# A change to a kernel

A Trainium2 kernel in Tile. Each change is traced through the code before it is run; then its result is given, and at the end why.

## The inputs

From the reference program:

~~~python
D_MODEL = 1024
BATCH = 1
SEQ = 256
DEPTH = 2
N_MIXERS = 2
N_ATTN_LAYERS = (DEPTH + 1) // 2
N_SSM_LAYERS = DEPTH // 2
HEAD_DIM = 64
N_HEADS = D_MODEL // (2 * HEAD_DIM)
Q_BLOCK = 128
REL_BUCKETS = 32
REL_MAX_DIST = 128
GROUP_CH = 16
GROUPS = D_MODEL // GROUP_CH
SSM_STATE = 64
SSM_CHUNK = 128
D_FF = 2816
FFN_RESIDUAL = 0.5
PLE_DIM = 256
N_NORMS = 8
RMS_EPS = 1e-6
NEG_INF = -1e30
kernel_name = "hybrid_diffattn_s5_macaron_trunk"
~~~

The reference program's inputs, by name, type and shape:

~~~text
x: float32 [1, 256, 1024]
p: float32 [2, 1, 256, 256]
norm_g: float32 [2, 8, 1024]
ffn_w_in: float32 [2, 2, 1024, 5632]
ffn_w_out: float32 [2, 2, 2816, 1024]
attn_w_qkv: float32 [1, 1024, 3072]
attn_w_o: float32 [1, 1024, 1024]
attn_lam: float32 [1, 4, 64]
attn_subln_g: float32 [1, 128]
rel_bias: float32 [32, 16]
ssm_lam_re: float32 [1, 64, 64]
ssm_lam_im: float32 [1, 64, 64]
ssm_log_dt: float32 [1, 64]
ssm_b_re: float32 [1, 64, 64, 16]
ssm_b_im: float32 [1, 64, 64, 16]
ssm_c_re: float32 [1, 64, 16, 64]
ssm_c_im: float32 [1, 64, 16, 64]
ssm_d: float32 [1, 1024]
ssm_w_glu: float32 [1, 1024, 2048]
ssm_b_glu: float32 [1, 2048]
ple_w_proj: float32 [2, 256, 1024]
ple_w_gate: float32 [2, 1024, 1024]
~~~

## The kernel

This version passes the check below. Parts that the changes do not touch are left out, as marked.

~~~python
import math
from contextlib import ExitStack, nullcontext
import concourse.bass as bass
import concourse.tile as tile
from concourse import mybir
from concourse.masks import make_identity
from concourse._compat import with_exitstack
F32 = mybir.dt.float32
F32R = mybir.dt.float32r
BF16 = mybir.dt.bfloat16
AF = mybir.ActivationFunctionType
ALU = mybir.AluOpType
AX = mybir.AxisListType
P = 128
D = 1024
KT = D // P
FF = 2816
FT = FF // P
NB = 9
OPT = {'a2h': 0,
 'at': {'attn': [3, 1], 'f00': [3, 2], 'f01': [6, 2], 'f11': [3, 2], 'glu': [3, 2], 'ple0': [4, 2]},
 'banks': {'000': 1, '001': 0, '020': 2, '021': 1, '140': 1, '141': 1, '160': 2, '161': 1},
# ... lines 23 to 36 left out
 'pt2': [1, 2],
# ... lines 38 to 47 left out
 'wait2': {},
 'xpr': [[1, 2, 3], []]}
LAG = 5
PJ_AT = OPT.get("pj", 6)
QKV_ORDER = [tuple(a) for a in OPT.get("order", [(0, 0), (1, 0), (0, 1), (1, 1), (2, 0), (2, 1)])]
LAG = OPT.get("lag", LAG)
EPS = 1e-6
NEG_INF = -1e30
MAGIC = 1.5 * 2.0 ** 23
TWO_PI = (6.28125, 0.0019350051879882812, 3.019916050561733e-07)
LN2 = (0.693145751953125, 1.4286068203094172e-06)
PRE_OFFSET = [800] * 7 + [0]
ACC = 4
SSM_OFFSET = OPT.get("ssm", 300)
HEAD_OFFSET = 300
STAGES = [("ffn", 0, 0), ("attn",), ("ffn", 0, 1), ("ple", 0),
          ("ffn", 1, 0), ("ssm",), ("ffn", 1, 1), ("ple", 1)]
TABLE_EVERY = OPT.get("every", 3)
LAMBDA_INIT = 0.8 - 0.6 * math.exp(0.0)
def bucket_ranges(n_buckets=32, max_dist=128, n=256):
    exact = n_buckets // 2
    of = []
    for d in range(n):
        if d < exact:
            of.append(d)
        else:
            large = exact + int(math.log(d / exact) / math.log(max_dist / exact) * (n_buckets - exact))
            of.append(min(large, n_buckets - 1))
    return [(of.index(b), n - of[::-1].index(b)) for b in range(n_buckets)]
class Weights:
    def __init__(self, nc, raw_pool, split_pool, specs):
        self.nc, self.raw_pool, self.split_pool = nc, raw_pool, split_pool
        self.specs, self.tiles, self.next = specs, {}, 0
        self.order = nullcontext
        self.limit = len(specs)
        self.hold = (nullcontext, nullcontext)
        self.on_pool = set()
        self.pending = []
        self.split_limit = len(specs)
        self.raws = 3
    def advance(self, upto, force=-1):
        nc = self.nc
        self.flush(force)
        while self.next < min(upto, len(self.specs), self.limit) and len(self.pending) < self.raws:
# ... lines 92 to 94 left out
            if shape is None:
                pair = [self.split_pool.tile([P, 1024], F32, tag=tag, name=f"{tag}{n}") for tag in ("hi", "lo")]
# ... lines 97 to 101 left out
            raw = self.raw_pool.tile([P, 1024], F32, tag="raw", name=f"raw{n}")
# ... lines 103 to 109 left out
    def flush(self, force):
        nc = self.nc
        while self.pending and self.pending[0][0] < max(self.split_limit, force + 1):
            n, raw = self.pending.pop(0)
            hi = self.split_pool.tile([P, 1024], F32R, tag="hi", name=f"hi{n}")
            lo = self.split_pool.tile([P, 1024], F32R, tag="lo", name=f"lo{n}")
            with self.hold[0]():
                nc.scalar.copy(hi, raw)
            with self.hold[1]():
                (nc.gpsimd if n in self.on_pool else nc.vector).tensor_tensor(lo, raw, hi.bitcast(F32), ALU.subtract)
            self.tiles[n] = (hi, lo)
NAMES = ["x", "p", "norm_g", "ffn_w_in", "ffn_w_out", "attn_w_qkv", "attn_w_o", "attn_lam", "attn_subln_g", "rel_bias",
# ... lines 122 to 124 left out
def trunk(ctx, tc, x, p, norm_g, ffn_w_in, ffn_w_out, attn_w_qkv, attn_w_o, attn_lam, attn_subln_g,
# ... lines 126 to 129 left out
    const = ctx.enter_context(tc.tile_pool(name="const", bufs=1))
    raw_pool = ctx.enter_context(tc.tile_pool(name="raw", bufs=3))
    split_pool = ctx.enter_context(tc.tile_pool(name="split", bufs=NB))
    act_pool = ctx.enter_context(tc.tile_pool(name="act", bufs=1))
    big_pool = ctx.enter_context(tc.tile_pool(name="big", bufs=1))
    work = ctx.enter_context(tc.tile_pool(name="work", bufs=2))
    small = ctx.enter_context(tc.tile_pool(name="small", bufs=4))
    dram = ctx.enter_context(tc.tile_pool(name="dram", bufs=1, space=bass.MemoryType.DRAM))
    ps_acc = ctx.enter_context(tc.tile_pool(name="ps_acc", bufs=ACC, space=bass.MemoryType.PSUM))
    ps_tr = ctx.enter_context(tc.tile_pool(name="ps_tr", bufs=2, space=bass.MemoryType.PSUM))
    ps_extra = {}
    def extra_banks(name):
        if "cm" in ps_extra:
            ps_extra["cm"].__exit__(None, None, None)
        ps_extra["cm"] = tc.tile_pool(name=name, bufs=1, space=bass.MemoryType.PSUM)
        ps_extra["pool"] = ps_extra["cm"].__enter__()
    def bank(tag, name):
        return ps_extra["pool"].tile([P, 512], F32, tag=tag, name=name)
    extra_banks("ps_attn")
    attn_pool_cm = tc.tile_pool(name="attn", bufs=2)
    ident = const.tile([P, P], F32, name="ident")
    make_identity(nc, ident)
    neg_half = const.tile([P, 8], F32, name="neg_half")
    nc.gpsimd.memset(neg_half, -0.5)
    xs = []
    for b in range(2):
        xb = const.tile([P, D], F32, name=f"x{b}")
# ... lines 157 to 159 left out
    g_nat = work.tile([P, P], F32, tag="gnat", name="g_nat", bufs=1)
    nc.scalar.dma_start(g_nat, norm_g.rearrange("i n (k c) -> (i n k) c", c=P))
    g_ps = ps_tr.tile([P, 512], F32, tag="tr", name="g_ps")
    nc.tensor.transpose(g_ps[:, :P], g_nat, ident)
    gT = const.tile([P, P], F32, name="gT")
    nc.vector.tensor_copy(gT, g_ps[:, :P])
    def gcol(i, n, k):
        j = (i * 8 + n) * KT + k
        return gT[:, j:j + 1]
    specs = []
    def unit(src, *shape):
        specs.append((src, shape))
        return len(specs) - 1
    def pair(a, b):
        specs.append(((a, b), None))
        return len(specs) - 1
# ... lines 176 to 188 left out
    def ple_units(i):
        return [unit(ple_w_gate[i, k * P:(k + 1) * P, :], 1024) for k in range(KT)]
    pp_d = dram.tile([2, 2, P, 512], F32, name="pp_d")
    def proj_units(i):
        return [unit(ple_w_proj[i, k * P:(k + 1) * P, :], 1024) for k in range(2)]
    def attn_units():
        qkv = []
        for n, (part, grp) in enumerate(QKV_ORDER):
            if n == PJ_AT:
                pj = proj_units(0)
            col = part * D + grp * 512
            qkv.append([unit(attn_w_qkv[0, kp * 256:(kp + 1) * 256, col:col + 512].rearrange(
                "(k p) n -> p k n", p=P), 2, 512) for kp in range(4)])
        if PJ_AT > 5:
            pj = proj_units(0)
        return qkv, pj, [unit(attn_w_o[0, k * P:(k + 1) * P, :], 1024) for k in range(KT)]
    if any(st[0] == "ssm" for st in stages):
        v_d = dram.tile([8, P, 1024], F32, name="v_d")
        o_d = dram.tile([8, P, 2, 512], F32, name="o_d")
        m_d = dram.tile([16, 64, 15, 16], F32, name="m_d")
        u_d = dram.tile([2, 2, P, 512], F32, name="u_d")
        t_d = dram.tile([P, 8, 1024], F32, name="t_d")
    def ssm_units():
        pj = proj_units(1)
        vs = [pair(v_d[2 * pr], v_d[2 * pr + 1]) for pr in range(2, 4)]
        tos = [pair(t_d[:, gp], o_d[gp].rearrange("p e x -> p (e x)")) for gp in range(8)]
        glu = []
        for c in range(2):
            for part in (1, 0):
                col = part * D + c * 512
                glu.append([unit(ssm_w_glu[0, kp * 256:(kp + 1) * 256, col:col + 512].rearrange(
                    "(k p) n -> p k n", p=P), 2, 512) for kp in range(4)])
        return pj, vs, tos, glu
# ... lines 222 to 231 left out
    W = Weights(nc, raw_pool, split_pool, specs)
# ... lines 233 to 236 left out
    def flat(u):
        return [u] if isinstance(u, int) else [a for e in u for a in flat(e)]
# ... lines 239 to 243 left out
    def take(b, n):
        W.advance(min(used[1] + NB, n + NB), n)
        used[b] = n + 1 if b == 1 else used[b]
        if b == 1:
            used[1] = n
        return W.tiles[n]
    marks = {}
    def after_transposes(b, key, left):
        at, step = OPT["at"].get(key, (0, 1))
        n = (at - left) // step + 1 if at else 0
        if b == 0 or n <= 0 or not marks.get(0):
            return nullcontext()
        return tc.issue_after(marks[0][min(2 * n, KT) - 1])
    def mm3(out_ap, st_hi, st_lo, w_hi, w_lo, start, stop):
        nc.tensor.matmul(out_ap, st_hi, w_hi, start=start, stop=False)
        nc.tensor.matmul(out_ap, st_hi, w_lo, start=False, stop=False)
        nc.tensor.matmul(out_ap, st_lo, w_hi, start=False, stop=stop)
    def urgent(key, which):
        return tc.high_priority(offset=100) if key in OPT[which] else nullcontext()
    def rsqrt_of(parts, eps, name):
        v = small.tile([P, 1], F32, tag="rs_v", name=f"v_{name}")
        if len(parts) == 2:
            nc.gpsimd.tensor_scalar(v, parts[0], parts[1], eps, ALU.add, ALU.add)
        else:
            nc.gpsimd.tensor_scalar(v, parts[0], eps, None, ALU.add)
        r = small.tile([P, 1], F32, tag="rs_r", name=f"r_{name}")
        nc.gpsimd.tensor_tensor(r, v, neg_half[:, 0:1], ALU.pow)
        return r
    def split_T(psum, hi, lo, scale):
        return (nc.scalar.activation(hi, psum, AF.Copy, scale=scale).ins,
                nc.vector.scalar_tensor_tensor(lo, psum, scale, hi.bitcast(F32), ALU.mult, ALU.subtract).ins)
    def split_plain(psum, hi, lo):
        nc.scalar.copy(hi, psum)
        nc.vector.tensor_tensor(lo, psum, hi.bitcast(F32), ALU.subtract)
    def pre_norm(b, i, n):
        xb = xs[b]
        hi = act_pool.tile([P, KT, P], F32R, tag=f"xT_hi{b}", name=f"xThi{i}{n}{b}")
        lo = act_pool.tile([P, KT, P], F32R, tag=f"xT_lo{b}", name=f"xTlo{i}{n}{b}")
        extra = OPT["banks"].get(f"{i}{n}{b}", 0)
        pts = [bank(f"a{j}", f"xT_ps{i}{n}{b}{j + 2}") for j in range(2)] if extra else []
        if extra < 2:
            pts = [ps_tr.tile([P, 512], F32, tag="tr", name=f"xT_ps{i}{n}{b}{j}") for j in range(2)] + pts
# ... lines 286 to 298 left out
        junk = work.tile([P, D], BF16, tag="sg", name=f"junk{i}{n}{b}")
        ss = small.tile([P, 1], F32, tag="ss", name=f"ss{i}{n}{b}")
# ... lines 301 to 304 left out
    def load_gain(i, n):
        t = work.tile([P, D], F32, tag="gain", name=f"gain{i}{n}", bufs=1)
        with W.order():
            nc.sync.dma_start(t, norm_g[i, n:n + 1, :].broadcast_to([P, D]))
        return t
    def post_norm(b, halves, gain, factor, name):
        xb = xs[b]
        parts = []
        junk = act_pool.tile([P, D], BF16, tag=f"xT_hi{b}", name=f"junk{name}")
        yg = act_pool.tile([P, D], F32, tag=f"xT_lo{b}", name=f"yg{name}")
        for j, h in enumerate(halves):
            s = small.tile([P, 1], F32, tag="ssp", name=f"ss{name}{j}")
# ... lines 317 to 331 left out
    def gain_for(i, n):
        if (i, n) not in gains:
            gains[(i, n)] = load_gain(i, n)
        return gains[(i, n)]
    def two_halves(b, accs, hi, lo, units, key):
        tail = OPT["tail"].get(key, 1)
        for k in range(len(units)):
# ... lines 339 to 349 left out
    def ffn(b, i, f, up, down):
        n = 0 if f == 0 else 4
        nm = f"{i}{f}{b}"
        with urgent(f"f{i}{f}", "first"):
            hi, lo, r = pre_norm(b, i, n)
        hT_hi = big_pool.tile([P, FT, P], F32R, tag=f"hT_hi{b}", name=f"hThi{nm}")
        hT_lo = big_pool.tile([P, FT, P], F32R, tag=f"hT_lo{b}", name=f"hTlo{nm}")
        for c in range(6):
            if c < 5:
                accs = []
                for part in range(2):
                    acc = ps_acc.tile([P, 512], F32, tag="acc", name=f"up{nm}{c}{part}")
# ... lines 362 to 372 left out
            else:
                acc = ps_acc.tile([P, 512], F32, tag="acc", name=f"up{nm}{c}")
# ... lines 375 to 383 left out
            sg = work.tile([P, 512], F32, tag="sg", name=f"sg{nm}{c}")
            nc.scalar.activation(sg[:, :w], gp, AF.Silu, scale=r)
            h = work.tile([P, 512], F32, tag="h", name=f"h{nm}{c}")
            nc.vector.scalar_tensor_tensor(h[:, :w], up_, r, sg[:, :w], ALU.mult, ALU.mult)
            pt = ps_tr.tile([P, 512], F32, tag="tr", name=f"hT_ps{nm}{c}")
# ... lines 389 to 394 left out
        accs = [ps_acc.tile([P, 512], F32, tag="acc", name=f"dn{nm}{j}") for j in range(2)]
# ... lines 396 to 398 left out
    def proj(b, i, proj_units):
        nm = f"proj{i}{b}"
        p_nat = work.tile([P, 256], F32, tag="h", name=f"pn{nm}")
        nc.scalar.dma_start(p_nat, p[i, 0, b * P:(b + 1) * P, :])
        pT_hi = act_pool.tile([P, 2, P], F32R, tag="pT_hi", name=f"pThi{nm}", bufs=1)
        pT_lo = act_pool.tile([P, 2, P], F32R, tag="pT_lo", name=f"pTlo{nm}", bufs=1)
        pt = ps_tr.tile([P, 512], F32, tag="tr", name=f"pT_ps{nm}")
# ... lines 406 to 408 left out
        pp = [ps_acc.tile([P, 512], F32, tag="acc", name=f"pp{nm}{j}") for j in range(2)]
# ... lines 410 to 415 left out
        for j in range(2):
            t = (ssm["pool"].tile([P, 512], F32, tag=f"pp{b}{j}", name=f"ppo{nm}{j}") if i else
                 work.tile([P, 512], F32, tag="h", name=f"ppo{nm}{j}"))
# ... lines 419 to 424 left out
    def ple(b, i, gate_units):
        nm = f"ple{i}{b}"
# ... lines 427 to 429 left out
        gt = [ps_acc.tile([P, 512], F32, tag="acc", name=f"gt{nm}{j}") for j in range(2)]
# ... lines 431 to 441 left out
        for j in range(2):
            sg = work.tile([P, 512], F32, tag="sg", name=f"sig{nm}{j}")
            nc.scalar.activation(sg, gt[j], AF.Sigmoid, scale=r)
            m = work.tile([P, 512], F32, tag="h", name=f"m{nm}{j}")
# ... lines 446 to 451 left out
    if any(st[0] == "attn" for st in stages):
# ... lines 453 to 455 left out
        qz = [attn_pool.tile([P, 4, 2, P], F32, tag=f"qz{b}", name=f"qz{b}", bufs=1) for b in range(2)]
# ... lines 457 to 459 left out
        rb_nat = work.tile([P, P], F32, tag="gnat", name="rb_nat", bufs=1)
# ... lines 461 to 464 left out
        rbT = const.tile([16, 32], F32, name="rbT")
        nc.vector.tensor_copy(rbT, rb_ps[0:16, 0:32])
        tab = work.tile([16, 384], F32, tag="sg", name="tab")
# ... lines 468 to 470 left out
        tab_d = dram.tile([16, 384], F32, name="tab_d")
        nc.gpsimd.dma_start(tab_d, tab)
        lam_b = work.tile([P, 4, 64], F32, tag="h", name="lam_b")
        nc.sync.dma_start(lam_b, attn_lam.rearrange("o a d -> o (a d)").broadcast_to([P, 256]).rearrange(
            "p (a d) -> p a d", a=4))
        lam_pr = work.tile([P, 2, 64], F32, tag="sg", name="lam_pr")
        for j in range(2):
            nc.vector.tensor_tensor(lam_pr[:, j], lam_b[:, 2 * j], lam_b[:, 2 * j + 1], ALU.mult)
        lam_s = const.tile([P, 2], F32, name="lam_s")
        nc.vector.tensor_reduce(lam_s, lam_pr, AX.X, ALU.add)
        lam_e = const.tile([P, 2], F32, name="lam_e")
        nc.scalar.activation(lam_e, lam_s, AF.Exp)
        neg_lam = const.tile([P, 1], F32, name="neg_lam")
        nc.vector.scalar_tensor_tensor(neg_lam, lam_e[:, 1:2], -LAMBDA_INIT, lam_e[:, 0:1], ALU.add, ALU.subtract)
        sub_g = const.tile([P, 1], F32, name="sub_g")
# ... lines 486 to 489 left out
    def attn_shared():
        if not shared:
            flat = [big_pool.tile([P, FT * P], F32, tag=f"hT_{nm}", name=f"attn_{nm}") for nm in ("hi0", "lo0")]
            shared["kT"] = flat[0][:, :2048].rearrange("p (h k) -> p h k", h=8)
            shared["v"] = flat[1][:, :2048].rearrange("p (t c) -> p t c", t=2)
            shared["oT"] = []
            for nm in ("hi1", "lo1"):
                t = big_pool.tile([P, 2, KT, P], F32R, tag=f"hT_{nm}", name=f"oT_{nm}")
                shared["oT"].append((t[:, 0], t[:, 1]))
            more = attn_pool.tile([P, 6, 256], F32, tag="at", name="at", bufs=1)
            shared["at"] = [t[:, 2048 + 256 * j:2304 + 256 * j] for t in flat for j in range(3)] + [more[:, j] for j in range(6)]
        return shared["kT"], shared["v"], shared["oT"]
    def weights_of(b, h):
        return shared["at"][h] if b else shared["at"][8 + h // 2][:, (h % 2) * P:(h % 2) * P + P]
    def scores(b, h):
        kT = shared["kT"]
        nk = P * (b + 1)
        nm = f"{h}_{b}"
        bias = attn_pool.tile([P, 2, 256], F32, tag="bias", name=f"bias{nm}", bufs=3)
# ... lines 509 to 515 left out
        s = attn_pool.tile([P, 2, 256], F32, tag="s", name=f"s{nm}", bufs=3)
        sv = s[:, :, 0:nk]
        nc.vector.tensor_tensor(sv, spv, bias[:, :, 0:nk], ALU.add)
        mx = small.tile([P, 2], F32, tag="mx", name=f"mx{nm}")
        nc.vector.tensor_reduce(mx, sv, AX.X, ALU.max, negate=True)
        z = small.tile([P, 2], F32, tag="z", name=f"z{nm}")
        for m in range(2):
            nc.scalar.activation(s[:, m, 0:nk], s[:, m, 0:nk], AF.Exp, bias=mx[:, m:m + 1], accum_out=z[:, m:m + 1])
        rz = small.tile([P, 2], F32, tag="rz", name=f"rz{nm}")
        nc.vector.reciprocal(rz, z)
        c1 = small.tile([P, 1], F32, tag="c1", name=f"c1{nm}")
        nc.vector.tensor_tensor(c1, rz[:, 1:2], neg_lam, ALU.mult)
        at = weights_of(b, h)
        nc.vector.tensor_scalar(at, s[:, 0, 0:nk], rz[:, 0:1], None, ALU.mult)
        nc.vector.scalar_tensor_tensor(at, s[:, 1, 0:nk], c1, at, ALU.mult, ALU.add)
    def attend(b, h, on):
        nk = P * (b + 1)
        nm = f"{h}_{b}"
        at = weights_of(b, h)
# ... lines 535 to 537 left out
        aT = attn_pool.tile([P, 256], F32, tag="aT", name=f"aT{nm}")
# ... lines 539 to 543 left out
    def attention(b, qkv_units, pj_units, o_units):
        nm = f"at{b}"
# ... lines 546 to 548 left out
        r8 = small.tile([P, 1], F32, tag="r8", name=f"r8{nm}")
# ... lines 550 to 552 left out
        def normed(grp, on):
            ss = small.tile([P, 4], F32, tag="ss4", name=f"ss{nm}{grp}")
            junk = work.tile([P, D], BF16, tag="sg", name=f"junk{nm}{grp}")
# ... lines 556 to 558 left out
            v4 = small.tile([P, 4], F32, tag="v4", name=f"v4{nm}{grp}")
            nc.gpsimd.tensor_scalar(v4, ss, 1.0 / P, EPS, ALU.mult, ALU.add)
            r4 = small.tile([P, 4], F32, tag="r4", name=f"r4{nm}{grp}")
            nc.gpsimd.tensor_tensor(r4, v4, neg_half[:, 0:4], ALU.pow)
            nc.vector.tensor_tensor(on, on, r4.broadcast_to([P, 4, P]), ALU.mult)
            pt = ps_tr.tile([P, 512], F32, tag="tr", name=f"oT_ps{nm}{grp}")
# ... lines 565 to 568 left out
        def attend_group(grp):
            ons[grp] = on = attn_pool.tile([P, 4, P], F32, tag=f"on{b}", name=f"on{nm}{grp}", bufs=2)
            with tc.high_priority(offset=HEAD_OFFSET):
                for h in range(grp * 4, grp * 4 + 4):
                    attend(b, h, on)
        ons = {}
        for n, (part, grp) in enumerate(QKV_ORDER):
            if n == PJ_AT:
                yield from proj(b, 0, pj_units)
            acc = ps_acc.tile([P, 512], F32, tag="acc", name=f"qkv{nm}{grp}{part}")
# ... lines 579 to 590 left out
            nat = work.tile([P, 512], F32, tag="sg", name=f"nat{nm}{grp}{part}")
            nc.scalar.activation(nat, acc, AF.Copy, scale=r8 if part == 0 else r)
            pt = ps_tr.tile([P, 512], F32, tag="tr", name=f"qkT{nm}{grp}{part}")
# ... lines 594 to 613 left out
        accs = [ps_acc.tile([P, 512], F32, tag="acc", name=f"wo{nm}{j}") for j in range(2)]
# ... lines 615 to 617 left out
    ssm = {}
    def cmul(eng, pool, out_r, out_i, ar, ai, br, bi, shape, nm, neg_i=False):
        n = math.prod(shape)
        def tmps(k):
            both = pool.tile([P, 512], F32, tag="pt", name=f"cm{nm}{k}", bufs=1)
            ts_ = [both[:, 256 * j:256 * j + n] for j in range(2)]
            return ts_ if len(shape) == 1 else [t.rearrange("p (a b) -> p a b", a=shape[0]) for t in ts_]
        t = tmps(0)
        eng.tensor_tensor(t[0], ar, br, ALU.mult)
        eng.tensor_tensor(t[1], ai, bi, ALU.mult)
        eng.tensor_tensor(out_r, t[0], t[1], ALU.subtract)
        t = tmps(2)
        eng.tensor_tensor(t[0], ar, bi, ALU.mult)
        eng.tensor_tensor(t[1], ai, br, ALU.mult)
        if neg_i:
            eng.scalar_tensor_tensor(out_i, t[0], -1.0, t[1], ALU.mult, ALU.subtract)
        else:
            eng.tensor_tensor(out_i, t[0], t[1], ALU.add)
    def exact_exp(out_, in_, n, nm):
        y, r, e = (small.tile([P, 32], F32, tag=f"ex{j}", name=f"ex{nm}{j}", bufs=1)[:, :n] for j in range(3))
        v = nc.vector
        two = small.tile([P, 32], F32, tag="ex3", name=f"ex{nm}3", bufs=1)[:, :n]
# ... lines 640 to 649 left out
    def ssm_exp():
        nat = work.tile([P, P], F32, tag="gnat", name="ssm_nat", bufs=1)
        dtt = const.tile([P, 2], F32, name="ssm_dt")
# ... lines 653 to 657 left out
        dt_ = const.tile([P, 2], F32, name="ssm_dt_exp")
# ... lines 659 to 664 left out
        lam = const.tile([P, 4, 32], F32, name="ssm_lam")
        nc.vector.tensor_copy(lam.rearrange("p a c -> p (a c)"), pt[:, :P])
        rho = const.tile([P, 32], F32, name="ssm_rho")
        exact_exp(rho, lam[:, 2, :], 32, "rho")
        ssm["lam"], ssm["rho"] = lam, rho
    def ssm_tables(pool, keep):
# ... lines 671 to 673 left out
        def tmp(nm):
            return pool.tile([P, 32], F32, tag=f"s_{nm}", name=f"st_{nm}", bufs=1)
# ... lines 676 to 684 left out
        sc = [(-1.0) ** j / math.factorial(2 * j + 1) for j in range(8)]
        cc = [(-1.0) ** j / math.factorial(2 * j) for j in range(9)]
        for acc, co in ((ps, sc), (pc, cc)):
# ... lines 688 to 692 left out
        ar, ai = (pool.tile([P, 9, 32], F32, tag=t, name=t, bufs=1) for t in ("ar", "ai"))
# ... lines 694 to 715 left out
        er = keep.tile([P, 8, 4, 32], F32, tag="er", name="er", bufs=1)
        ei = keep.tile([P, 8, 4, 32], F32, tag="ei", name="ei", bufs=1)
        rh = keep.tile([P, 8, 4, 32], F32, tag="rh", name="rh", bufs=1)
# ... lines 719 to 725 left out
        ssm["er"], ssm["ei"], ssm["rh"] = er, ei, rh
# ... lines 727 to 738 left out
        nr, den, t1, t2 = tmp("n"), tmp("y"), tmp("z2"), tmp("ps")
# ... lines 740 to 755 left out
        for nm, src in (("re", ssm_b_re), ("im", ssm_b_im)):
            t = pool.tile([P, 32, 16], F32, tag="v" + nm[0], name=f"braw{nm}", bufs=1)
            nc.sync.dma_start(t, src[0].rearrange("(c e) p h -> (e p) c h", e=2))
            bb.append(t)
        br = pool.tile([P, 32, 16], F32, tag="br", name="br", bufs=1)
        bi = pool.tile([P, 32, 16], F32, tag="bi", name="bi", bufs=1)
        gb = pool.tile([P, 32, 16], F32, tag="cn", name="gb", bufs=1)
# ... lines 763 to 772 left out
        cs = []
        for nm, src in (("re", ssm_c_re), ("im", ssm_c_im)):
            ct = pool.tile([P, 4, 8, 16], F32, tag=f"c{nm}", name=f"c{nm}", bufs=1)
            csrc = src[0].rearrange("(a g) h p -> (g h) a p", g=8)
            for hf in range(2):
                cn = pool.tile([P, 4, 2, 64], F32, tag="cn", name=f"cn{nm}{hf}", bufs=1)
# ... lines 779 to 784 left out
                for e in range(2):
                    v.tensor_copy(ct[64 * e:64 * e + 64, 2 * hf:2 * hf + 2], pv[64 * e:64 * e + 64, :, :, e, :])
            cs.append(ct)
            yield
        c_re, c_im = cs
        msb = pool.tile([P, 8, 2, 4, 16], F32, tag="msb", name="msb", bufs=1)
        cps = []
        for j in range(2):
            cp = pool.tile([P, 4, 2, 16], F32, tag=f"cp{j}", name=f"cp{j}", bufs=1)
# ... lines 794 to 798 left out
        def products(out_r, out_i, ar_, ai_, br_, bi_, nm):
            g = nc.gpsimd
            t = pool.tile([P, 512], F32, tag="pt", name=f"pt{nm}", bufs=1).rearrange("p (q k h) -> p q k h", q=4, k=8)
            g.tensor_tensor(out_r, ar_, br_, ALU.mult)
            g.tensor_tensor(t, ai_, bi_, ALU.mult)
            g.tensor_tensor(out_r, out_r, t, ALU.subtract)
            g.tensor_tensor(out_i, ai_, br_, ALU.mult)
            g.tensor_tensor(t, ar_, bi_, ALU.mult)
            g.tensor_tensor(out_i, out_i, t, ALU.add)
        zt = pool.tile([16, 112], F32, tag="vr", name="zt", bufs=1)
# ... lines 809 to 811 left out
        for gp in range(8):
            vr = pool.tile(shp, F32, tag="vr", name=f"vr{gp}", bufs=1)
            vi = pool.tile(shp, F32, tag="vi", name=f"vi{gp}", bufs=1)
            A = [t[:, :, gp, 0:8].broadcast_to(shp) for t in a4]
            B = [t[:, :, gp:gp + 1, :].broadcast_to(shp) for t in b4]
            products(vr, vi, *A, *B, f"v{gp}")
            for e in range(2):
                sl = slice(64 * e, 64 * e + 64)
                nc.gpsimd.tensor_copy(cps[0][sl, :, e, :], c_re[sl, :, gp, :])
                nc.gpsimd.tensor_scalar(cps[1][sl, :, e, :], c_im[sl, :, gp, :], -1.0, None, ALU.mult)
            for i in range(2):
                vt = pool.tile([P, 2, 4, 64], F32, tag="cn", name=f"vt{gp}{i}", bufs=1)
# ... lines 824 to 836 left out
            mt = work.tile([P, P], F32, tag="gnat", name=f"mt{gp}", bufs=1)
# ... lines 838 to 842 left out
            o_r = pool.tile(shp, F32, tag="vr", name=f"or{gp}", bufs=1)
            o_i = pool.tile(shp, F32, tag="vi", name=f"oi{gp}", bufs=1)
            A = [t[:, :, gp, 1:9].broadcast_to(shp) for t in a4]
            C = [t[:, :, gp:gp + 1, :].broadcast_to(shp) for t in cs]
            products(o_r, o_i, *A, *C, f"o{gp}")
            for e in range(2):
                for ri, t in enumerate((o_r, o_i)):
                    nc.sync.dma_start(o_d[gp, ri * 64:ri * 64 + 64, e, :],
                                        t[64 * e:64 * e + 64].rearrange("p q t h -> p (q t h)"))
            yield
        m16 = msb.rearrange("p g e q h -> p (g e q) h")
        for q in range(4):
            db = pool.tile([16, 16, 16], F32, tag="cn", name=f"db{q}", bufs=1)
            nc.gpsimd.dma_start(db, ssm_d[:, 256 * q:256 * q + 256].rearrange("o (g h) -> o g h", h=16).broadcast_to([16, 16, 16]))
            dg = pool.tile([16, 16, 16], F32, tag="vi", name=f"dg{q}", bufs=1)
# ... lines 858 to 870 left out
    def ssm_u(b):
        if "A" not in ssm:
            gr = big_pool.tile([P, 640], F32, tag="hT_lo0", name="ssm_sel")
# ... lines 874 to 876 left out
            nc.vector.tensor_reduce(ssm["one"], ident.rearrange("p (j s) -> p s j", s=8), AX.X, ALU.add)
# ... lines 878 to 882 left out
            ssm["A"] = big_pool.tile([P, 8, 256], F32, tag="hT_hi0", name="ssmA")
# ... lines 884 to 895 left out
        junk = act_pool.tile([P, D], BF16, tag=f"xT_hi{b}", name=f"junku{b}")
        ss = small.tile([P, 1], F32, tag="ss", name=f"ssu{b}")
# ... lines 898 to 900 left out
    def take2(n):
        W.advance(min(used[1] + NB, n + NB), n)
        used[0] = used[1] = n
        return W.tiles[n]
    def ssm_core(pool, vs, tos):
        A = ssm["A"]
        if OPT["sl"] is not None:
            W.split_limit = min(plan[("ssm",)][3][0])
        ush_xf = big_pool.tile([P, 2560], F32, tag="hT_hi1", name="ush")
        ush = ush_xf[:, :2048].rearrange("p (g t) -> p g t", t=P)
        A2 = big_pool.tile([P, 16, 8, 16], F32, tag="hT_lo1", name="ssmA2")
# ... lines 912 to 924 left out
        for g4 in range(4):
            pt = ps_tr.tile([P, 512], F32, tag="tr", name=f"u_ps{g4}")
            for j in range(4):
                G = 4 * g4 + j
# ... lines 929 to 931 left out
        S_xf = big_pool.tile([P, 2560], F32, tag="hT_lo0", name="ssmS")
        S = S_xf[:, :2048].rearrange("p (g r e n) -> p g r e n", g=8, r=2, e=2)
        xfs = [[t[:, 2048 + 256 * e:2304 + 256 * e].rearrange("p (c j) -> p c j", j=32) for e in range(2)]
               for t in (S_xf, ush_xf)]
        yg = big_pool.tile([P, 2, 8, 8, 16], F32, tag="hT_hi0", name="ssmY")
        X = []
        zeros = pool.tile([1, 512], BF16, tag="zeros", name="zeros", bufs=1)
        nc.gpsimd.memset(zeros, 0.0)
        def grouped(out_ap, st_, w, **flags):
            for q in range(4):
                nc.tensor.matmul(out_ap[32 * q:32 * q + 32], st_[:, 32 * q:32 * q + 32], w[:, q * P:(q + 1) * P],
                                 skip_group_check=True, **flags)
        def products(pr):
            acc = ps_acc.tile([P, 512], F32, tag="acc", name=f"y_ps{pr}")
            nc.tensor.matmul(acc, zeros[:, :P], zeros, start=True, stop=False, skip_group_check=True)
            for gg in range(2):
                tt, to = take2(tos[2 * pr + gg])
                for e in range(2):
                    j = 2 * gg + e
                    grouped(acc[:, j * P:(j + 1) * P], ush[:, 4 * pr + j, :], tt[:, e * 512:e * 512 + 512],
                            start=False, stop=False)
            return acc
        def outputs(pr, acc):
            for gg in range(2):
                tt, to = W.tiles[tos[2 * pr + gg]]
                for e in range(2):
                    j = 2 * gg + e
                    grouped(acc[:, j * P:(j + 1) * P], X[pr][e][:, gg * P:(gg + 1) * P], to[:, e * 512:e * 512 + 512],
                            start=False, stop=True)
            nc.scalar.activation(yg[:, pr // 2, :, 4 * (pr % 2):4 * (pr % 2) + 4, :].rearrange("p t g h -> p g t h"),
                                 acc.rearrange("p (g t h) -> p g t h", g=4, t=8), AF.Gelu_apprx_tanh)
        for pr in range(4):
# ... lines 964 to 972 left out
            st = ps_tr.tile([P, 512], F32, tag="tr", name=f"st_ps{pr}")
# ... lines 974 to 978 left out
            er, ei, rh = (ssm[k][:, 2 * pr:2 * pr + 2].rearrange("p g q j -> p (g q j)") for k in ("er", "ei", "rh"))
            er2 = er.rearrange("p (o x) -> p o x", o=1).broadcast_to([P, 2, 256])
            if pr % 2:
                r4 = big_pool.tile([P, 5, 2, 256], F32, tag="hT_lo1", name=f"rt{pr}")
                r4 = [r4[:, j] for j in range(5)]
            else:
                r4 = [act_pool.tile([P, 2, 2, 256], F32, tag=f"xT_{x}{pr // 2}", name=f"rt{x}{pr}") for x in ("hi", "lo")]
                r4 = [t[:, j] for t in r4 for j in range(2)]
            def rt(nm):
                if nm == "s" and pr % 2 == 0:
                    return work.tile([P, 2, 256], F32, tag="sg", name=f"rts{pr}")
                return r4["abcds".index(nm)]
            v = nc.vector
            t1, t2, w, y = rt("a"), rt("b"), rt("c"), rt("d")
            v.tensor_tensor(t1, stv, er2, ALU.mult)
            if pr in OPT["pt2"]:
                sc = rt("s")
                nc.scalar.copy(sc, stv)
                nc.gpsimd.tensor_tensor(t2[:, 0], sc[:, 1], ei, ALU.mult)
                nc.gpsimd.tensor_tensor(t2[:, 1], sc[:, 0], ei, ALU.mult)
                v.tensor_tensor(w[:, 0], t1[:, 0], t2[:, 0], ALU.add)
                v.tensor_tensor(w[:, 1], t1[:, 1], t2[:, 1], ALU.subtract)
            else:
                v.tensor_tensor(t2[:, 0], stv[:, 1], ei, ALU.mult)
                v.scalar_tensor_tensor(t2[:, 1], stv[:, 0], -1.0, ei, ALU.mult, ALU.mult)
                v.tensor_tensor(w, t1, t2, ALU.add)
            for ri in range(2):
                v.tensor_tensor_scan(y[:, ri], rh, w[:, ri], 0.0, ALU.mult, ALU.add)
            t1, t2 = rt("a"), rt("b")
            v.tensor_tensor(t1, y, er2, ALU.mult)
            nc.gpsimd.tensor_tensor(t2[:, 0], y[:, 1], ei, ALU.mult)
            nc.gpsimd.tensor_tensor(t2[:, 1], y[:, 0], ei, ALU.mult)
            t1v, t2v = (t.rearrange("p r (c j) -> p r c j", j=32) for t in (t1, t2))
            xe = []
            for e in range(2):
                xf = xfs[pr % 2][e]
                nc.gpsimd.memset(xf[:, :, 0:1], 0.0)
                sl = slice(64 * e, 64 * e + 64)
                (nc.gpsimd if pr in OPT["xpr"][e] else v).tensor_tensor(xf[0:64, :, 1:32], t1v[sl, 0, :, 0:31], t2v[sl, 0, :, 0:31], ALU.subtract)
                xl = v.scalar_tensor_tensor(xf[64:128, :, 1:32], t1v[sl, 1, :, 0:31], -1.0, t2v[sl, 1, :, 0:31],
                                       ALU.mult, ALU.subtract)
                xe.append(xf.rearrange("p c j -> p (c j)"))
            X.append(xe)
# ... lines 1022 to 1025 left out
            if pr:
                outputs(pr - 1, acc_y)
            acc_y = products(pr)
            if pr == OPT["sl"]:
                W.hold = nullcontext, nullcontext
        outputs(3, acc_y)
        yT = [(act_pool.tile([P, KT, P], F32R, tag=f"xT_hi{b}", name=f"yThi{b}"),
               act_pool.tile([P, KT, P], F32R, tag=f"xT_lo{b}", name=f"yTlo{b}")) for b in range(2)]
        for hf in range(2):
            for tt in range(2):
                pt = ps_tr.tile([P, 512], F32, tag="tr", name=f"y_tr{hf}{tt}")
# ... lines 1037 to 1044 left out
    def glu_bias(c):
        if ("bt", c) not in ssm:
            ssm["bt", c] = bt = ssm["pool"].tile([P, 2, 512], F32, tag="bglu", name=f"bglu{c}", bufs=2)
            for part in range(2):
                with W.order():
                    nc.sync.dma_start(bt[:, part], ssm_b_glu[:, part * D + c * 512:part * D + (c + 1) * 512].broadcast_to([P, 512]))
        return ssm["bt", c]
    def ssm_glu(b, glu):
        nm = f"glu{b}"
        gain = gain_for(1, 3) if not OPT["g3"] else None
        hi, lo = ssm["yT"][b]
        ms = []
        for c in range(2):
# ... lines 1058 to 1060 left out
            accs = [ps_acc.tile([P, 512], F32, tag="acc", name=f"z{nm}{c}{part}") for part in range(2)]
            for part, acc in enumerate(accs):
                units = glu[2 * c + part]
                def half(kp, kk):
                    k = kp * 2 + kk
                    sl = slice(kk * 512, (kk + 1) * 512)
                    wh, wl = W.tiles[units[kp]]
                    with after_transposes(b, "glu", KT - k + (0 if part and c else 100)):
                        mm3(acc, hi[:, k, :], lo[:, k, :], wh[:, sl], wl[:, sl], k == 0, k == KT - 1)
# ... lines 1070 to 1078 left out
            z2 = work.tile([P, 512], F32, tag="sg", name=f"z2{nm}{c}")
            m = work.tile([P, 512], F32, tag="h", name=f"m{nm}{c}")
# ... lines 1081 to 1090 left out
        if b == 0:
            for _ in range(OPT["wait2"].get("glu", 0)):
                yield
    has_ssm = any(st[0] == "ssm" for st in stages)
# ... lines 1095 to 1098 left out
    def start_tables():
        if any(st[0] == "attn" for st in stages):
            attn_pool_cm.__exit__(None, None, None)
        extra_banks("ps_tables")
        if has_ssm:
            pre["keep_cm"] = tc.tile_pool(name="ssm_keep", bufs=1)
            pre["tab_cm"] = tc.tile_pool(name="ssm_tab", bufs=1)
            keep = ctx.enter_context(pre["keep_cm"])
            tab_pool = pre["tab_cm"].__enter__()
            gen = ssm_tables(tab_pool, keep)
            pre["gen"] = gen
    def tables_step():
        if pre["gen"] is not None:
            try:
                with tc.high_priority(offset=-PRE_OFFSET[min(pre["n"], len(PRE_OFFSET) - 1)]):
                    pre["every"] = next(pre["gen"]) or TABLE_EVERY
                pre["n"] += 1
            except StopIteration:
                pre["gen"] = None
                pre["tab_cm"].__exit__(None, None, None)
                ssm["pool"] = pool = ctx.enter_context(tc.tile_pool(name="ssm_work", bufs=1))
    def load_v():
        for pr in range(2):
            ssm["V", pr] = [ssm["pool"].tile([P, 1024], F32, tag=("bglu", "vx")[pr], name=f"V{pr}{j}", bufs=2)
                            for j in range(2)]
            for j in range(2):
                nc.sync.dma_start(ssm["V", pr][j], v_d[2 * pr + j])
    def end_tables():
        while pre["gen"] is not None:
            tables_step()
        extra_banks("ps_ssm")
# ... lines 1130 to 1189 left out
_OUT_SHAPE = (1, 256, 1024)
def kernel(**inputs):
# ... lines 1192 to 1194 left out
    nc = _bacc.Bacc("TRN2", target_bir_lowering=False, num_devices=1)
    arrays, args = {}, []
    for name in NAMES:
        a = _np.ascontiguousarray(inputs[name])
        arrays[f"in_{name}_dram"] = a
        args.append(nc.dram_tensor(f"in_{name}_dram", a.shape, mybir.dt.from_np(a.dtype), kind="ExternalInput").ap())
    out = nc.dram_tensor("out_0_dram", _OUT_SHAPE, F32, kind="ExternalOutput").ap()
# ... lines 1202 to 1206 left out
~~~

## The check

Each version is built for the chip and then run in the instruction-level simulator with its race detector on. The run must end, and the outputs must be finite and agree with the reference within bounds. A version can fail by a data race, a semaphore race, a deadlock, NaN or inf, wrong values, a read of memory that it has not written, or a refusal by the build. The simulator fills memory that was never written with NaN and refuses most reads of bytes that still belong to an earlier tile. Tile gives a tile its slot at its first write; tiles of one tag take their slots in the order in which the code first writes them, while other ready work may be reordered; a deadlock over slots is found when the kernel is built.

## Change 1, to the kernel above

~~~diff
--- before.py
+++ after.py
@@ -34,7 +34,7 @@
  'pj': 6,
  'pool': {},
  'post': {'pnat0': 1, 'pnglu0': 2},
- 'pt2': [1, 2],
+ 'pt2': [],
  'qz': 0,
  'sl': 1,
  'slh': 1,
@@ -45,8 +45,7 @@
  'vl': 8,
  'vpre': 2,
  'wait': 3,
- 'wait2': {},
- 'xpr': [[1, 2, 3], []]}
+ 'wait2': {}}
 LAG = 5
 PJ_AT = OPT.get("pj", 6)
 QKV_ORDER = [tuple(a) for a in OPT.get("order", [(0, 0), (1, 0), (0, 1), (1, 1), (2, 0), (2, 1)])]
@@ -714,7 +713,8 @@
             cmul(v, pool, vr_, vi_, ur, ui, ur, ui, [32], f"sq{m}")
             ur, ui = vr_, vi_
         er = keep.tile([P, 8, 4, 32], F32, tag="er", name="er", bufs=1)
-        ei = keep.tile([P, 8, 4, 32], F32, tag="ei", name="ei", bufs=1)
+        eis = keep.tile([P, 2, 8, 4, 32], F32, tag="ei", name="eis", bufs=1)
+        ei = eis[:, 1]
         rh = keep.tile([P, 8, 4, 32], F32, tag="rh", name="rh", bufs=1)
         nc.gpsimd.memset(er[:, :, :, 0:1], 1.0)
         nc.gpsimd.memset(ei[:, :, :, 0:1], 0.0)
@@ -723,7 +723,7 @@
         v.tensor_copy(er[:, :, :, 1], ur.rearrange(perm, q=4))
         v.tensor_copy(ei[:, :, :, 1], ui.rearrange(perm, q=4))
         nc.gpsimd.tensor_copy(rh[:, :, :, 1:32], r8.rearrange(perm, q=4).broadcast_to([P, 8, 4, 31]))
-        ssm["er"], ssm["ei"], ssm["rh"] = er, ei, rh
+        ssm["er"], ssm["eis"], ssm["rh"] = er, eis, rh
         yield
         erf, eif = (t.rearrange("p g q j -> p (g q) j") for t in (er, ei))
         for m in (1, 2, 4, 8, 16):
@@ -736,6 +736,8 @@
                      b_r, b_i, [16, w], f"e{m}{h}")
             if m >= 4:
                 yield
+        nc.gpsimd.tensor_scalar(eis[:, 0].rearrange("p g q j -> p (g q j)"), ei.rearrange("p g q j -> p (g q j)"), -1.0, None,
+                                ALU.mult)
         nr, den, t1, t2 = tmp("n"), tmp("y"), tmp("z2"), tmp("ps")
         v.tensor_scalar(nr, ar[:, 1, :], -1.0, None, ALU.add)
         v.tensor_tensor(t1, lam[:, 0, :], lam[:, 0, :], ALU.mult)
@@ -783,10 +785,14 @@
                     nc.tensor.transpose(pt[:, a * P:(a + 1) * P], cn[:, a].rearrange("p d n -> p (d n)"), ident)
                 pv = pt.rearrange("p (q g e h) -> p q g e h", q=2, g=8, e=2)
                 for e in range(2):
-                    v.tensor_copy(ct[64 * e:64 * e + 64, 2 * hf:2 * hf + 2], pv[64 * e:64 * e + 64, :, :, e, :])
+                    dst, src_ = ct[64 * e:64 * e + 64, 2 * hf:2 * hf + 2], pv[64 * e:64 * e + 64, :, :, e, :]
+                    if nm == "re":
+                        v.tensor_copy(dst, src_)
+                    else:
+                        v.tensor_scalar(dst, src_, -1.0, None, ALU.mult)
             cs.append(ct)
             yield
-        c_re, c_im = cs
+        c_re, c_in = cs
         msb = pool.tile([P, 8, 2, 4, 16], F32, tag="msb", name="msb", bufs=1)
         cps = []
         for j in range(2):
@@ -796,15 +802,15 @@
         b4 = [t.rearrange("p (q g) h -> p q g h", q=4) for t in (br, bi)]
         a4 = [t.rearrange("p k (q g) -> p q g k", q=4) for t in (ar, ai)]
         shp = [P, 4, 8, 16]
-        def products(out_r, out_i, ar_, ai_, br_, bi_, nm):
+        def products(out_r, out_i, ar_, ai_, br_, bi_, nm, conj=False):
             g = nc.gpsimd
             t = pool.tile([P, 512], F32, tag="pt", name=f"pt{nm}", bufs=1).rearrange("p (q k h) -> p q k h", q=4, k=8)
             g.tensor_tensor(out_r, ar_, br_, ALU.mult)
             g.tensor_tensor(t, ai_, bi_, ALU.mult)
-            g.tensor_tensor(out_r, out_r, t, ALU.subtract)
-            g.tensor_tensor(out_i, ai_, br_, ALU.mult)
-            g.tensor_tensor(t, ar_, bi_, ALU.mult)
-            g.tensor_tensor(out_i, out_i, t, ALU.add)
+            g.tensor_tensor(out_r, out_r, t, ALU.add if conj else ALU.subtract)
+            g.tensor_tensor(out_i, ar_, bi_, ALU.mult)
+            g.tensor_tensor(t, ai_, br_, ALU.mult)
+            g.tensor_tensor(out_i, out_i, t, ALU.subtract if conj else ALU.add)
         zt = pool.tile([16, 112], F32, tag="vr", name="zt", bufs=1)
         nc.gpsimd.memset(zt, 0.0)
         nc.gpsimd.dma_start(m_d[:, :, 0:7, :].rearrange("i g k o -> i g (k o)"),
@@ -818,7 +824,7 @@
             for e in range(2):
                 sl = slice(64 * e, 64 * e + 64)
                 nc.gpsimd.tensor_copy(cps[0][sl, :, e, :], c_re[sl, :, gp, :])
-                nc.gpsimd.tensor_scalar(cps[1][sl, :, e, :], c_im[sl, :, gp, :], -1.0, None, ALU.mult)
+                nc.gpsimd.tensor_copy(cps[1][sl, :, e, :], c_in[sl, :, gp, :])
             for i in range(2):
                 vt = pool.tile([P, 2, 4, 64], F32, tag="cn", name=f"vt{gp}{i}", bufs=1)
                 pt = bank("a0", f"v_ps{gp}{i}")
@@ -844,11 +850,9 @@
             o_i = pool.tile(shp, F32, tag="vi", name=f"oi{gp}", bufs=1)
             A = [t[:, :, gp, 1:9].broadcast_to(shp) for t in a4]
             C = [t[:, :, gp:gp + 1, :].broadcast_to(shp) for t in cs]
-            products(o_r, o_i, *A, *C, f"o{gp}")
-            for e in range(2):
-                for ri, t in enumerate((o_r, o_i)):
-                    nc.sync.dma_start(o_d[gp, ri * 64:ri * 64 + 64, e, :],
-                                        t[64 * e:64 * e + 64].rearrange("p q t h -> p (q t h)"))
+            products(o_r, o_i, *A, *C, f"o{gp}", conj=True)
+            for ri, t in enumerate((o_r, o_i)):
+                nc.sync.dma_start(o_d[gp, :, ri, :], t.rearrange("p q t h -> p (q t h)"))
             yield
         m16 = msb.rearrange("p g e q h -> p (g e q) h")
         for q in range(4):
@@ -931,8 +935,7 @@
                 ush[:, 4 * g4:4 * g4 + 4, :].rearrange("p a t -> p (a t)"), pt)
         S_xf = big_pool.tile([P, 2560], F32, tag="hT_lo0", name="ssmS")
         S = S_xf[:, :2048].rearrange("p (g r e n) -> p g r e n", g=8, r=2, e=2)
-        xfs = [[t[:, 2048 + 256 * e:2304 + 256 * e].rearrange("p (c j) -> p c j", j=32) for e in range(2)]
-               for t in (S_xf, ush_xf)]
+        xfs = [t[:, 2048:2560].rearrange("p (r c j) -> p r c j", r=2, j=32) for t in (S_xf, ush_xf)]
         yg = big_pool.tile([P, 2, 8, 8, 16], F32, tag="hT_hi0", name="ssmY")
         X = []
         zeros = pool.tile([1, 512], BF16, tag="zeros", name="zeros", bufs=1)
@@ -941,25 +944,33 @@
             for q in range(4):
                 nc.tensor.matmul(out_ap[32 * q:32 * q + 32], st_[:, 32 * q:32 * q + 32], w[:, q * P:(q + 1) * P],
                                  skip_group_check=True, **flags)
+        accs_y = {}
         def products(pr):
-            acc = ps_acc.tile([P, 512], F32, tag="acc", name=f"y_ps{pr}")
-            nc.tensor.matmul(acc, zeros[:, :P], zeros, start=True, stop=False, skip_group_check=True)
+            hf = pr // 2
+            if pr % 2 == 0:
+                accs_y[hf] = [ps_acc.tile([P, 512], F32, tag="acc", name=f"y_ps{hf}{e}") for e in range(2)]
+                for acc in accs_y[hf]:
+                    nc.tensor.matmul(acc, zeros[:, :P], zeros, start=True, stop=False, skip_group_check=True)
             for gg in range(2):
                 tt, to = take2(tos[2 * pr + gg])
+                c0 = (2 * (pr % 2) + gg) * P
                 for e in range(2):
-                    j = 2 * gg + e
-                    grouped(acc[:, j * P:(j + 1) * P], ush[:, 4 * pr + j, :], tt[:, e * 512:e * 512 + 512],
+                    grouped(accs_y[hf][e][:, c0:c0 + P], ush[:, 4 * pr + 2 * gg + e, :], tt[:, e * 512:e * 512 + 512],
                             start=False, stop=False)
-            return acc
-        def outputs(pr, acc):
+        def outputs(pr):
+            hf = pr // 2
             for gg in range(2):
                 tt, to = W.tiles[tos[2 * pr + gg]]
+                c0 = (2 * (pr % 2) + gg) * P
+                for r in range(2):
+                    for e in range(2):
+                        sl = slice(64 * e, 64 * e + 64)
+                        grouped(accs_y[hf][e][:, c0:c0 + P], X[pr][sl, r, gg * P:(gg + 1) * P], to[sl, r * 512:r * 512 + 512],
+                                start=False, stop=r == 1)
+            if pr % 2:
                 for e in range(2):
-                    j = 2 * gg + e
-                    grouped(acc[:, j * P:(j + 1) * P], X[pr][e][:, gg * P:(gg + 1) * P], to[:, e * 512:e * 512 + 512],
-                            start=False, stop=True)
-            nc.scalar.activation(yg[:, pr // 2, :, 4 * (pr % 2):4 * (pr % 2) + 4, :].rearrange("p t g h -> p g t h"),
-                                 acc.rearrange("p (g t h) -> p g t h", g=4, t=8), AF.Gelu_apprx_tanh)
+                    nc.scalar.activation(yg[:, hf].rearrange("p t (x e) h -> p e t x h", e=2)[:, e],
+                                         accs_y[hf][e].rearrange("p (x t h) -> p t x h", x=4, t=8), AF.Gelu_apprx_tanh)
         for pr in range(4):
             vv = ssm["V", pr] if pr < 2 else take2(vs[pr - 2])
             for gg in range(2):
@@ -976,59 +987,39 @@
                 for gg in range(2):
                     nc.tensor.transpose(stv[:, ri, gg * P:(gg + 1) * P],
                                         S[:, 2 * pr + gg, ri].rearrange("p e n -> p (e n)"), ident)
-            er, ei, rh = (ssm[k][:, 2 * pr:2 * pr + 2].rearrange("p g q j -> p (g q j)") for k in ("er", "ei", "rh"))
+            er, rh = (ssm[k][:, 2 * pr:2 * pr + 2].rearrange("p g q j -> p (g q j)") for k in ("er", "rh"))
             er2 = er.rearrange("p (o x) -> p o x", o=1).broadcast_to([P, 2, 256])
-            if pr % 2:
-                r4 = big_pool.tile([P, 5, 2, 256], F32, tag="hT_lo1", name=f"rt{pr}")
-                r4 = [r4[:, j] for j in range(5)]
+            eis = ssm["eis"][:, :, 2 * pr:2 * pr + 2].rearrange("p r g q j -> p r (g q j)")
+            if pr == 1:
+                r4 = big_pool.tile([P, 4, 2, 256], F32, tag="hT_lo1", name=f"rt{pr}")
+                t1, t2, w, y = (r4[:, j] for j in range(4))
             else:
-                r4 = [act_pool.tile([P, 2, 2, 256], F32, tag=f"xT_{x}{pr // 2}", name=f"rt{x}{pr}") for x in ("hi", "lo")]
-                r4 = [t[:, j] for t in r4 for j in range(2)]
-            def rt(nm):
-                if nm == "s" and pr % 2 == 0:
-                    return work.tile([P, 2, 256], F32, tag="sg", name=f"rts{pr}")
-                return r4["abcds".index(nm)]
+                r4 = [act_pool.tile([P, 2, 2, 256], F32, tag=f"xT_{x}{pr // 2 % 2 if pr < 3 else 0}", name=f"rt{x}{pr}")
+                      for x in ("hi", "lo")]
+                t1, t2, w, y = (t[:, j] for t in r4 for j in range(2))
             v = nc.vector
-            t1, t2, w, y = rt("a"), rt("b"), rt("c"), rt("d")
             v.tensor_tensor(t1, stv, er2, ALU.mult)
-            if pr in OPT["pt2"]:
-                sc = rt("s")
-                nc.scalar.copy(sc, stv)
-                nc.gpsimd.tensor_tensor(t2[:, 0], sc[:, 1], ei, ALU.mult)
-                nc.gpsimd.tensor_tensor(t2[:, 1], sc[:, 0], ei, ALU.mult)
-                v.tensor_tensor(w[:, 0], t1[:, 0], t2[:, 0], ALU.add)
-                v.tensor_tensor(w[:, 1], t1[:, 1], t2[:, 1], ALU.subtract)
-            else:
-                v.tensor_tensor(t2[:, 0], stv[:, 1], ei, ALU.mult)
-                v.scalar_tensor_tensor(t2[:, 1], stv[:, 0], -1.0, ei, ALU.mult, ALU.mult)
-                v.tensor_tensor(w, t1, t2, ALU.add)
+            v.tensor_tensor(t2, stv[:, ::-1], eis, ALU.mult)
+            v.tensor_tensor(w, t1, t2, ALU.subtract)
             for ri in range(2):
                 v.tensor_tensor_scan(y[:, ri], rh, w[:, ri], 0.0, ALU.mult, ALU.add)
-            t1, t2 = rt("a"), rt("b")
             v.tensor_tensor(t1, y, er2, ALU.mult)
-            nc.gpsimd.tensor_tensor(t2[:, 0], y[:, 1], ei, ALU.mult)
-            nc.gpsimd.tensor_tensor(t2[:, 1], y[:, 0], ei, ALU.mult)
+            (nc.gpsimd if pr in OPT["pt2"] else v).tensor_tensor(t2, y[:, ::-1], eis, ALU.mult)
+            xf = xfs[pr % 2]
+            nc.gpsimd.memset(xf[:, :, :, 0:1], 0.0)
             t1v, t2v = (t.rearrange("p r (c j) -> p r c j", j=32) for t in (t1, t2))
-            xe = []
-            for e in range(2):
-                xf = xfs[pr % 2][e]
-                nc.gpsimd.memset(xf[:, :, 0:1], 0.0)
-                sl = slice(64 * e, 64 * e + 64)
-                (nc.gpsimd if pr in OPT["xpr"][e] else v).tensor_tensor(xf[0:64, :, 1:32], t1v[sl, 0, :, 0:31], t2v[sl, 0, :, 0:31], ALU.subtract)
-                xl = v.scalar_tensor_tensor(xf[64:128, :, 1:32], t1v[sl, 1, :, 0:31], -1.0, t2v[sl, 1, :, 0:31],
-                                       ALU.mult, ALU.subtract)
-                xe.append(xf.rearrange("p c j -> p (c j)"))
-            X.append(xe)
+            xl = v.tensor_tensor(xf[:, :, :, 1:32], t1v[:, :, :, 0:31], t2v[:, :, :, 0:31], ALU.add)
+            X.append(xf.rearrange("p r c j -> p r (c j)"))
             if pr == OPT["sl"]:
                 W.split_limit = len(specs)
                 if OPT["slh"]:
                     W.hold = nullcontext, lambda: tc.issue_after(xl.ins)
             if pr:
-                outputs(pr - 1, acc_y)
-            acc_y = products(pr)
+                outputs(pr - 1)
+            products(pr)
             if pr == OPT["sl"]:
                 W.hold = nullcontext, nullcontext
-        outputs(3, acc_y)
+        outputs(3)
         yT = [(act_pool.tile([P, KT, P], F32R, tag=f"xT_hi{b}", name=f"yThi{b}"),
                act_pool.tile([P, KT, P], F32R, tag=f"xT_lo{b}", name=f"yTlo{b}")) for b in range(2)]
         for hf in range(2):
@@ -1192,7 +1183,7 @@
     import numpy as _np
     import concourse.bacc as _bacc
     from concourse.bass_utils import run_bass_kernel_spmd as _run
-    nc = _bacc.Bacc("TRN2", target_bir_lowering=False, num_devices=1)
+    nc = _bacc.Bacc("TRN2", target_bir_lowering=False, num_devices=1, dynamic_dma_scratch_size=8192)
     arrays, args = {}, []
     for name in NAMES:
         a = _np.ascontiguousarray(inputs[name])
~~~

### Trace

1. The diff, hunk by hunk.
- OPT: `pt2` emptied, `xpr` removed.
- `ei` becomes plane 1 of `eis` [P,2,8,4,32], tag "ei" in `keep`; `ssm["eis"]` stored.
- New GpSimd op writes `eis[:, 0] = -ei`.
- Imaginary `ct` negated on copy out of PSUM (`c_in`).
- Table `products` gains `conj`.
- `cps[1]` becomes a plain copy of `c_in`.
- `o_d` stored as `o_d[gp, :, ri, :]`, 128 partitions.
- `xfs` viewed as [r=2, c=8, j=32].
- Core `products`/`outputs`: two "acc" tiles per `hf`, K=64 matmuls, Gelu on odd `pr`.
- Rotation rewritten with `[:, ::-1]`; scratch tags changed.
- `dynamic_dma_scratch_size=8192`.

2. `eis`: is plane 0 complete before it is read? It is written after the `m` loop over (1,2,4,8,16), which fills j up to 31 of `ei`; columns 0 and 1 come from the memset and copy. The first reader is in `ssm_core`, under the same tile. GpSimd on SBUF, both views contiguous, 1024 elements. `keep` grows 8·4·32·4 = 4096 B per partition; the scratch shrinks from the 16 KiB the Trainium skill page SBUF — State Buffer gives to 8192 B, freeing 8192 B. The net is 4096 B more room. The view `p r g q j -> p r (g q j)` after slicing g to two values groups 256 contiguous elements.

3. Table signs. Non-conj: `out_i = ar·bi + ai·br`, the old sum reordered. Conj with bi = −ci: `o_r = ar·cr − ai·ci`, unchanged; `o_i = −ar·ci − ai·cr`, the negative of the old value. `cps[1]` = −c_im as before. Any other reader of `cs` in `ssm_tables` lines left out is not visible.

4. Rotation signs. With `eis[0] = −ei`, `eis[1] = ei` and the r axis reversed: `t2[0] = −st1·ei`, `t2[1] = st0·ei`. `w = t1 − t2` gives `w0 = st0·er + st1·ei`, `w1 = st1·er − st0·ei`, equal to the old else branch. After the scan, `xf0 = y0·er − y1·ei` (old: same) and `xf1 = y1·er + y0·ei` (old: its negative). Both factors of the imaginary term flipped sign, so the product is unchanged.

5. Legality of the reversed operands. `stv[:, ::-1]` is the only PSUM input of its op; the step on r is −256 elements inside one partition row, within 16 bits. All SBUF inputs start at partition 0, so the old cross-quadrant operands are gone. Whether the builder takes a negative slice is not printed.

6. Layout of the output products. `o_d[gp, :, ri, :]` has partition (e p), so `to[sl, r*512:r*512+512]` holds group e, part r. `X[pr][sl, r, gg*P:...]` is [64,128] starting on the same partition, 0 or 64, as `to[sl]`. All 512 columns of `xf` are written: memset j=0, add j=1..31. Column blocks: pr=0 → c0 0,128; pr=1 → 256,384; pr=2 → 0,128 of `accs_y[1]`; pr=3 → 256,384. So x = 2(pr%2)+gg, and `(x e)` gives g = 4(pr%2)+2gg+e, equal to the old `4*(pr%2)+j`. Input `p (x t h) -> p t x h` and output `[:, e]` are both [P,8,4,16]. The Gelu mapping holds.

7. Row tiles and banks in `outputs`. e=0 uses PE rows 0–63 and writes `accs_y[hf][0]`; e=1 uses rows 64–127 and writes `accs_y[hf][1]`. These are two live tiles, so two banks, and these two row tiles never meet each other directly.

8. Neighbours on TensorE: does each bank see only one row tile? It does not. Bank `accs_y[0][1]` receives K=128 writes from `products` (row position 0), a K=1 zero matmul (row 0), and K=64 writes at row 64 from `outputs`. Code order: products(0), outputs(0), products(1), outputs(1). The last matmuls of `products(0)` are gg=1, e=1, K=128 into `accs_y[0][1]` columns 128–255. The first of `outputs(0)` are e=0 into the other bank, then e=1 at row 64 into `accs_y[0][1]`. The Trainium skill page PSUM — Partial Sum Buffer states that different row tiles cannot access one bank at once and software must synchronise them; the measured error is for different row tiles of one tiling mode. A K=128 matmul occupies all 128 rows, overlapping rows 64–127, so it is not a disjoint tile able to run beside the K=64 one. The skill page TensorE: Matmul & The Clock Gate states that matmuls start and end in program order, and overlap comes from distinct row groups.

9. The disjoint case: the zero matmul `zeros[:, :P]`, K=1, row group 0, into `accs_y[hf][1]`, against row-64 writes of `outputs`. Between them lie the 16 K=128 matmuls of `products(0)` (gg=0,1), and those that `outputs` accumulates onto touch the same bytes, so zero → products → outputs is the queue order on one engine. In code order the full-row matmuls lie between the two disjoint tiles. For bank e=0, K=1, K=64 and K=128 all start at row 0.

10. Accumulation bits. One `start=True` matmul per bank covers 128 partitions × 512 columns with zeros and sets every bit; nothing later sets `start`. `stop=True` in `outputs(0)` precedes `products(1)` into columns 256–511 of the same bank; the last flag has no effect on the bits, and every matmul carries `skip_group_check=True`. Gelu reads follow `outputs(1)` and `outputs(3)`, the last writers.

11. "acc" slots, bufs=4. `accs_y[0]` takes two at products(0), released after Gelu at pr=2's `outputs(1)`. `accs_y[1]` is first written in products(2), after that in code order. Printed peak: 2, at most 4 when overlapped. The V matmuls (lines 964–972) are left out; at their point in each trip after pr=0 two slots are held against one before, leaving two.

12. Scratch tags. pr=0: xT_*0; pr=1: hT_lo1, 4·512·4 = 8192 B, below 11264; pr=2: `2//2%2` = 1; pr=3: xT_*0 again. Each tile is 4096 B. The pr=0 tiles are last read by `xl` of pr=0 (`hi`) and by the multiply of `y` into `t2` before it (`lo`), which do not depend on pr=3; `yT` on the same tags is written after Gelu, downstream of pr=3's `xl`. The cycle question closes there. `xfs[0]` is rewritten at pr=2, after `outputs(0)` at pr=1 in code; `outputs(1)` reads `xfs[1]` before pr=3 rewrites it. `W.tiles[tos]` lifetimes are as before.

13. DMA scratch halved. GpSimd-queue DMAs include the `m_d` zero fill, 16×64 runs of 112 floats: 1024 descriptors per side, 16 B each, over rings on 16 partitions, about 1 KiB per partition, under 8192 B. Other GpSimd DMAs sit in unprinted lines.

14. Forecast. Signs, layouts, slots and bits agree with the old version. The riskiest new access is the row-64 matmul into `accs_y[hf][1]`; the per-e tile list `accs_y[hf] = [... for e in range(2)]` keeps the two K=64 row tiles in separate banks. A residual chance remains of a bank conflict reported between the K=64 and K=128 writes, or a refusal of the reversed view. The version is expected to pass.

Verdict before the run: it passes the check (chance of passing: 66 in 100).

### Result

The version passed the check. It also gave the right result on a Trainium2 chip.

## Why change 1 passed

A near version failed with a data race:

~~~text
PsumBankConflict: PSUM bank conflict (core 0): PE WRITE(y_ps0_7161) and the earlier PE WRITE(y_ps0_7161) both use PSUM bank 2, partitions 0-31, and nothing orders them: the earlier instruction is PE instruction #3542 and engine PE is only synchronized with PE instructions through #3521. PSUM collision: two Tensor Engine matmuls from different row tiles (stationary operands at SBUF partitions 0 and 64, tiling mode 64x32) write the same PSUM bank quadrant (partitions 0-31 and 0-31) without ordering. The PE array runs different row tiles of one tiling mode concurrently; on trn2 this is NRT error 1004 (PSUM_COLLISION) at 4 or more fp32 columns per matmul and silently wrong sums at 1-2 columns.
[cut]
~~~

From that version to this one (the hunks that bear on the fault; one other is left out):

~~~diff
--- before.py
+++ after.py
@@ -945,24 +945,31 @@
                 nc.tensor.matmul(out_ap[32 * q:32 * q + 32], st_[:, 32 * q:32 * q + 32], w[:, q * P:(q + 1) * P],
                                  skip_group_check=True, **flags)
+        accs_y = {}
         def products(pr):
-            acc = ps_acc.tile([P, 512], F32, tag="acc", name=f"y_ps{pr}")
-            nc.tensor.matmul(acc, zeros[:, :P], zeros, start=True, stop=False, skip_group_check=True)
+            hf = pr // 2
+            if pr % 2 == 0:
+                accs_y[hf] = [ps_acc.tile([P, 512], F32, tag="acc", name=f"y_ps{hf}{e}") for e in range(2)]
+                for acc in accs_y[hf]:
+                    nc.tensor.matmul(acc, zeros[:, :P], zeros, start=True, stop=False, skip_group_check=True)
             for gg in range(2):
                 tt, to = take2(tos[2 * pr + gg])
+                c0 = (2 * (pr % 2) + gg) * P
                 for e in range(2):
-                    j = 2 * gg + e
-                    grouped(acc[:, j * P:(j + 1) * P], ush[:, 4 * pr + j, :], tt[:, e * 512:e * 512 + 512],
+                    grouped(accs_y[hf][e][:, c0:c0 + P], ush[:, 4 * pr + 2 * gg + e, :], tt[:, e * 512:e * 512 + 512],
                             start=False, stop=False)
-            return acc
-        def outputs(pr, acc):
+        def outputs(pr):
+            hf = pr // 2
             for gg in range(2):
                 tt, to = W.tiles[tos[2 * pr + gg]]
+                c0 = (2 * (pr % 2) + gg) * P
                 for r in range(2):
                     for e in range(2):
-                        j, sl = 2 * gg + e, slice(64 * e, 64 * e + 64)
-                        grouped(acc[:, j * P:(j + 1) * P], X[pr][sl, r, gg * P:(gg + 1) * P], to[sl, r * 512:r * 512 + 512],
+                        sl = slice(64 * e, 64 * e + 64)
+                        grouped(accs_y[hf][e][:, c0:c0 + P], X[pr][sl, r, gg * P:(gg + 1) * P], to[sl, r * 512:r * 512 + 512],
                                 start=False, stop=r == 1)
-            nc.scalar.activation(yg[:, pr // 2, :, 4 * (pr % 2):4 * (pr % 2) + 4, :].rearrange("p t g h -> p g t h"),
-                                 acc.rearrange("p (g t h) -> p g t h", g=4, t=8), AF.Gelu_apprx_tanh)
+            if pr % 2:
+                for e in range(2):
+                    nc.scalar.activation(yg[:, hf].rearrange("p t (x e) h -> p e t x h", e=2)[:, e],
+                                         accs_y[hf][e].rearrange("p (x t h) -> p t x h", x=4, t=8), AF.Gelu_apprx_tanh)
         for pr in range(4):
             vv = ssm["V", pr] if pr < 2 else take2(vs[pr - 2])
~~~

The riskiest place is `outputs`, which now issues 64-row matmuls: `X[pr][sl, r, ...]` and `to[sl, ...]` start at partition 0 for e=0 and at 64 for e=1. With `grouped` writing 32 partitions at a time, these are two row tiles of mode 64x32, alternating with no wait between them.

The rule comes from the message: different row tiles of one tiling mode run concurrently and must not write one bank quadrant unordered. Disjoint columns do not help.

The near version wrote both e into one tile, `acc[:, j * P:(j + 1) * P]` with `j = 2 * gg + e`. The message names `y_ps0_7161` twice, in bank 2, partitions 0-31, with stationary operands at partitions 0 and 64. The only 64-row matmuls into that tile are the e=0 and e=1 matmuls of `outputs` for pr=0.

Here `accs_y[hf] = [ps_acc.tile(...) for e in range(2)]` and `grouped(accs_y[hf][e][:, c0:c0 + P], ...)` give each row tile its own live tile, hence its own bank. A bank then takes 64-row writes from one start partition only; its other writers are the 128-row matmuls of `products` and the one-row zero matmul. The passing kernel before the change contracted all 128 rows in `outputs`, so its single `acc` had no second row tile.

The trace in hindsight. The forecast was right. Step 7 decided it: e=0 and e=1 write two live tiles, so two banks. Step 9's count holds: `products(0)` issues 2 gg × 2 e × 4 q = 16 matmuls, 8 of them into `accs_y[0][1]`. Step 12 overstates when it puts the Gelu downstream of pr=3's `xl`: that holds for hf=1 only, since the Gelu of hf=0 follows `outputs(1)` in the trip pr=2, and the writes of `yT` are in left-out lines. Step 13 is wrong that the other GpSimd DMAs sit in unprinted lines: `nc.gpsimd.dma_start(tab_d, tab)` and the load of `db` are printed. The result settles three doubts: the build accepts `[:, ::-1]`, the race detector reports nothing between 64-row and 128-row writes into one bank, and `dynamic_dma_scratch_size=8192` suffices; the chip run was also right. Steps 3, 11 and 13 rested on left-out lines, and step 13's ring capacity was an estimate. Step 8's claim that a full-row matmul cannot overlap a 64-row one was an inference.

To carry over. When a change splits a 128-row contraction into matmuls whose operands start at different partitions (0 and 64), check that each row tile of that mode writes its own PSUM tile; different columns of one bank are not enough.
